# Transformer block with convolution and gated recurrence mixers, Strassen-style feed-forward

A Trainium2 kernel in Tile, and a series of changes to it. Each change is traced through the code, then its result is given.

The kernel runs 640 tokens, one 512-token prompt and eight 16-token streams, through convolution and recurrent heads, an output projection, a gated feed-forward and two norms. Large products split each fp32 operand into a high and a low part and accumulate three matmuls in PSUM, and the feed-forward uses a seven-product block scheme whose down passes follow `DOWN`. The heads' recurrences, most of the norms and the operand preparation are Python generators in `lanes` and `fillers`, which `tick` and `fill` advance between matmuls, while `later` holds deferred PSUM readers. `tc.manual_schedule` names PE, DVE and Activation, so their instructions keep code order. Tile's dependency tracking and the slot counts of the pools order everything else.

## The inputs

The reference program's inputs, by name, type and shape:

~~~text
x_prompt: float32 [1, 512, 2048]
x_sample: float32 [8, 16, 2048]
cache_conv: float32 [1, 8, 30, 1024]
state_hgrn: float32 [1, 8, 8, 128, 128]
w_in: float32 [1, 2048, 6144]
b_in: float32 [1, 6144]
w_dw: float32 [1, 31, 1024]
b_dw: float32 [1, 1024]
conv_norm_g: float32 [1, 1024]
conv_norm_b: float32 [1, 1024]
hg_lower_bounds: float32 [2, 1024]
hg_norm_g: float32 [1, 128]
w_out: float32 [1, 2048, 2048]
ln1_g: float32 [1, 2048]
ln1_b: float32 [1, 2048]
w_gate: float32 [1, 2048, 5632]
w_up: float32 [1, 2048, 5632]
w_down: float32 [1, 5632, 2048]
ln2_g: float32 [1, 2048]
ln2_b: float32 [1, 2048]
~~~

## The kernel

This version passes the check below. Parts that the changes do not touch are left out, as marked.

~~~python
from collections import deque
from contextlib import ExitStack
import numpy as np
import concourse.bass as bass
import concourse.tile as tile
from concourse import mybir
from concourse._compat import with_exitstack
F32 = mybir.dt.float32
F32R = mybir.dt.float32r
U8 = mybir.dt.uint8
AF = mybir.ActivationFunctionType
ALU = mybir.AluOpType
AX = mybir.AxisListType
PSUM = bass.MemoryType.PSUM
P = 128
D = 2048
KD = D // P
NTOK = 640
TH = NTOK // 2
SEQ = 512
NB = 8
LB = 16
CW = 1024
CT = CW // P
TAPS = 31
HIST = TAPS - 1
HEADS = 8
DFF = 5632
FT = DFF // P
QUADS = FT // 2
PAIRS_OUT = KD // 2
DOWN = (1, 2, 6, 7, 4, 5, 3)
EARLY = 20
ALPHA = 2.0 ** 0.25
EPS = 1e-5
DEFER = 4
NORM_AT = 6
PRODUCTS = ((1, 2), (6, 7), (5, 3), (4,))
STORED = ((4,), (6, 7), (5, 3))
BUDGET = 2.5
PER_TRANSFER = 84
SHARE = 0.8
SPARE = 1.8
MIXERS = "c0 c1 h0 c2 h1 c3 c4 h2 c5 h3 c6 c7 h4 h5 h6 h7".split()
LEVELS = (2, 4, 8, 16, 32, 64)
C_BIN = 0
C_WDW = C_BIN + 48
C_BDW = C_WDW + CT * TAPS
C_CNG = C_BDW + CT
C_CNB = C_CNG + CT
C_LB = C_CNB + CT
C_NG = C_LB + 2 * HEADS
# ... lines 53 to 56 left out
NPAR = C_L2B + KD
M_ID = 0
M_ONES = M_ID + P
M_PAIRS = M_ONES + P
M_STREAM = M_PAIRS + P
NCON = M_STREAM + NB
@with_exitstack
def kernel_body(ctx, tc, xT, cacheT, s_in, w_in, w_out, w_last, w_gate, w_up, w_down,
# ... lines 65 to 67 left out
    cp = ctx.enter_context(tc.tile_pool(name="cp", bufs=1))
    wp = ctx.enter_context(tc.tile_pool(name="wp", bufs=3))
    xp = ctx.enter_context(tc.tile_pool(name="xp", bufs=1))
    tp = ctx.enter_context(tc.tile_pool(name="tp", bufs=4))
    sp = ctx.enter_context(tc.tile_pool(name="sp", bufs=2))
    dp = ctx.enter_context(tc.tile_pool(name="dp", bufs=1, space=bass.MemoryType.DRAM))
    pg = ctx.enter_context(tc.tile_pool(name="pg", bufs=2, space=PSUM))
    ph = ctx.enter_context(tc.tile_pool(name="ph", bufs=2, space=PSUM))
    def psg():
        return pg.tile([P, 2, 512], F32, tag="g", name="psg")
    def psd():
        return ph.tile([P, 2, 512], F32, tag="h", name="psd")
    def psh():
        return ph.tile([P, 1024], F32, tag="h", name="psh")
    def tmp(shape=(P, NTOK)):
        return tp.tile(list(shape), F32, tag="tmp", name="tmp")
    ctx.enter_context(tc.manual_schedule(engines={mybir.EngineType.PE, mybir.EngineType.DVE, mybir.EngineType.Activation}))
    mixer = ExitStack()
    hp = mixer.enter_context(tc.tile_pool(name="hp", bufs=1))
    par = cp.tile([P, NPAR], F32, name="par")
    con = cp.tile([P, NCON], F32, name="con")
    msk = cp.tile([P, len(LEVELS), P // 2], U8, name="msk")
    def col(i):
        return par[:, i:i + 1]
# ... lines 92 to 95 left out
    eps = cp.tile([P, 1], F32, name="eps")
    vec.memset(eps, EPS)
    warm = cp.tile([P, 1], F32, name="warm")
    def load_constants():
        nc.sync.dma_start(par, params)
        nc.sync.dma_start(con, consts)
        mraw = hp.tile([P, len(LEVELS), P // 2], F32, tag="s0", name="mraw")
        nc.sync.dma_start(mraw, masks)
        pool.tensor_copy(msk, mraw)
    lanes = []
    fillers = deque()
    credit = [0.0]
    def tick(budget=BUDGET):
        credit[0] = min(credit[0], 0.0) + budget
        for g in list(lanes):
            try:
                credit[0] -= next(g)
            except StopIteration:
                lanes.remove(g)
        for g in list(fillers):
            while credit[0] > 0:
                try:
                    cost = next(g)
                except StopIteration:
                    fillers.remove(g)
                    break
                if cost is None:
                    break
                credit[0] -= cost
    def fill():
        try:
            return next(fillers[0])
        except StopIteration:
            fillers.popleft()
            return 0.0
    def finish(g):
        for _ in g:
            pass
    def part(src, hi, lo, lows=None):
        act.copy(hi, src)
        low = lambda: vec.tensor_tensor(lo, src, hi.bitcast(F32), op=ALU.subtract)
        lows.append(low) if lows is not None else low()
    def columns(w, n=4):
        hi, lo = w
        return [(hi[:, P * q:P * (q + 1)], lo[:, P * q:P * (q + 1)]) for q in range(n)]
# ... lines 141 to 145 left out
    def take(ahead=None):
        if ahead is None:
            ahead = len(rings) - 1
        while (feed or sources) and len(ready) <= ahead:
            if not sources:
                sources.append(feed.popleft()())
            src = sources.popleft()
            n = src.shape[-1]
            hi, lo = (rings[0].tile([P, 512], F32R, tag=tag, name=tag, bufs=3 if rings[0] is wp else 1)[:, :n]
                      for tag in ("hi", "lo"))
            rings.rotate(-1)
            part(src, hi, lo, lows)
            if feed:
                sources.append(feed.popleft()())
            ready.append(columns((hi, lo), n // P))
        while len(lows) > len(ready) - 1:
            lows.popleft()()
        return ready.popleft()
    def settle():
        while lows:
            lows.popleft()()
    def feed_weights(*srcs, offset=2500):
        raws = []
        def width(src):
            return src.shape[-1] * (src.shape[1] if len(src.shape) == 3 else 1)
        def raw():
            if not raws:
                with tc.high_priority(offset=offset):
                    t = wp.tile([P, 1024], F32, tag="raw", name="raw")
# ... lines 175 to 187 left out
    def split(kt, half, src, lows=None):
        t = xp.tile([P, 2, TH], F32R, tag=f"x{kt}_{half}", name="x")
        part(src, t[:, 0], t[:, 1], lows)
        return t[:, 0], t[:, 1]
    background = deque()
    since = [0]
    def mac(out, w, x, start, stop):
        since[0] += 3 * len(x)
        if since[0] >= PER_TRANSFER and background:
            since[0] = 0
            background.popleft()()
        for ps, (xh, xl) in zip(out, x):
            pe.matmul(ps, w[0], xh, start=start, stop=False)
            pe.matmul(ps, w[0], xl, start=False, stop=False)
        for ps, (xh, xl) in zip(out, x):
            pe.matmul(ps, w[1], xh, start=False, stop=stop)
# ... lines 204 to 215 left out
    xs = {}
    def load_x(kt):
        t = tmp()
        with tc.high_priority(offset=5000):
            nc.sync.dma_start(t, xT[:, kt])
        xs[kt] = [split(kt, h, t[:, TH * h:TH * (h + 1)]) for h in range(2)]
# ... lines 222 to 239 left out
    lbt = cp.tile([P, 5 * HEADS], F32, name="lbt")
    lm, e0, e1, lb, oml = (lbt[:, HEADS * i:HEADS * (i + 1)] for i in range(5))
    def lower_bounds():
# ... lines 243 to 251 left out
        vec.tensor_scalar(oml, lb, -1.0, 1.0, op0=ALU.mult, op1=ALU.add)
    def log_rsqrt(dst, v):
        act.activation(dst, v, AF.Ln)
        yield 0.0
        act.activation(dst, dst, AF.Exp, scale=-0.5)
    def newton(dst, v, scr):
        vec.tensor_tensor(scr, dst, dst, op=ALU.mult)
        vec.scalar_tensor_tensor(scr, scr, -0.5, v, op0=ALU.mult, op1=ALU.mult)
        vec.scalar_tensor_tensor(dst, scr, 1.5, dst, op0=ALU.add, op1=ALU.mult)
    def both(ps):
        return ps[:, :, :TH]
    def by_half(t):
        return t.rearrange("p (h n) -> p h n", h=2)
    HALF = QUADS * P
    s_d = {i: [dp.tile([P, HALF], F32, name=f"s{i}_{p}") for p in range(PAIRS_OUT)] for i in (5, 7, 6, 3)}
    def quarter_of(p, r, c):
        return w_down[2 * p + r, :, HALF * c:HALF * (c + 1)]
# ... lines 269 to 280 left out
    def new_mixed(i):
        if i % 2 == 0:
            mixed[i // 2, "pair"] = xp.tile([P, 2, NTOK], F32, tag=f"mx{i // 2}", name="mx")
        mixed[i] = mixed[i // 2, "pair"][:, i % 2]
        return mixed[i]
    def conv_tile(c):
# ... lines 287 to 289 left out
        u = hp.tile([P, HIST + SEQ], F32, tag="u", name="u", bufs=2)
        us = hp.tile([P, NB, HIST + LB], F32, tag="us", name="us", bufs=2)
# ... lines 292 to 295 left out
        def streams(ap):
            return ap.rearrange("p (b l) -> p b l", b=NB)
        def gate():
            act.activation(by_half(cv), both(pb), AF.Sigmoid, bias=col(C_BIN + CT + c))
# ... lines 300 to 334 left out
    csum = sp.tile([P, NTOK], F32, tag="sums", name="csum")
    def conv_sum(c):
        if c == 1:
            vec.tensor_tensor(csum, mixed[0], mixed[1], op=ALU.add)
        elif c > 1:
            vec.tensor_tensor(csum, csum, mixed[c], op=ALU.add)
    def mean_of(t, out, n):
        for i in range(0, n, TH):
            j = i // TH
            pe.matmul(out[:, 512 * j:512 * j + TH], ones, t[:, i:i + TH], start=True, stop=True)
    def conv_norm():
# ... lines 346 to 348 left out
        mv, *spare = [sp.tile([P, NTOK], F32, tag=tag, name="cn") for tag in ("xr", "xr", "sums")]
# ... lines 350 to 362 left out
        mean_of(csum, var, NTOK)
        rs, (v, sc) = csum, spare
        act.activation(by_half(v), by_half_ps(var), AF.Identity, bias=eps, scale=float(D // CW))
        yield from log_rsqrt(rs, v)
        yield 0.0
        newton(rs, v, sc)
        yield 2.2
        for c in range(CT + 2):
            if c < CT:
                vec.tensor_tensor(mixed[c], mixed[c], rs, op=ALU.mult)
            if c > 1:
                vec.tensor_tensor(mixed[c - 2], mixed[c - 2], spare[c % 2], op=ALU.mult)
            if 0 < c <= CT:
                for func, out in ((AF.Sigmoid, spare[(c - 1) % 2]), (AF.Identity, mixed[c - 1])):
                    act.activation(out, mixed[c - 1], func, bias=col(C_CNB + c - 1), scale=col(C_CNG + c - 1))
            yield 1.4
    def by_half_ps(ps):
        return ps.rearrange("p (h n) -> p h n", h=2)[:, :, :TH]
    qm = hp.tile([P, NB, P], F32, name="qm")
    pool.memset(qm, 0.0)
    def silu_from(ps, dst, bias):
        sg = tmp()
        act.activation(by_half(sg), both(ps), AF.Sigmoid, bias=bias)
        vec.scalar_tensor_tensor(by_half(dst), both(ps), bias, by_half(sg), op0=ALU.add, op1=ALU.mult)
    def wide(tag):
        return sp.tile([P, NTOK], F32, tag=tag, name=tag, bufs=1)
    def blk(t, c):
        return t[:, P * c:P * (c + 1)]
    def chunks(t, n):
        return t[:, :P * n].rearrange("p (c t) -> p c t", t=P)
    def transposed(src, dst=None):
        ps = psh()
        for c in range(5):
            pe.transpose(blk(ps, c), blk(src, c), ident)
        if dst is not None:
            act.copy(dst, ps[:, :NTOK])
        return ps
    def head(h, each=None):
        nt = 2 * CT + h
        f, k, q, late = wide("a0"), wide("a1"), wide("a2"), {}
        def out():
            ps = psg()
            return ps, [ps[:, 0, :TH], ps[:, 1, :TH]]
        def forget():
            sf = tmp()
            act.activation(by_half(sf), both(pf), AF.Sigmoid, bias=col(C_BIN + nt + HEADS))
            vec.tensor_scalar(f, sf, oml[:, h:h + 1], lb[:, h:h + 1], op0=ALU.mult, op1=ALU.add)
            vec.tensor_scalar(k, f, -1.0, 1.0, op0=ALU.mult, op1=ALU.add)
            return 0.8
        def query():
            silu_from(pq, q, col(C_BIN + nt))
            lanes.append(recurrence(h, f, k, q, late))
            return 0.8
        def value():
            late["v"] = wide("a4")
            act.activation(by_half(late["v"]), both(pi), AF.Identity, bias=col(C_BIN + nt + 2 * HEADS))
        def output_gate():
            late["g"] = wide("a7")
            silu_from(pgt, late["g"], col(C_BIN + nt + 3 * HEADS))
            return 0.8
# ... lines 423 to 430 left out
    def recurrence(h, f, k, q, late):
        s0 = hp.tile([P, NB, P], F32, tag="s0", name="s0")
        pool.dma_start(s0, s_in[:, h].rearrange("b k v -> k b v"))
        a = wide("a3")
        def upper(t, c, m):
            return blk(t, c).rearrange("p (b two m) -> p b two m", two=2, m=m)[:, :, 1]
        ps = psh()
# ... lines 438 to 443 left out
        for c in range(5):
            odd = blk(q, c).rearrange("p (b two) -> p b two", two=2)[:, :, 1]
            pe.matmul(blk(ps, c)[:, P // 2:], blk(k, c), odd, start=True, stop=True)
        by_pair = a.rearrange("p (c b two) -> p c two b", two=2, b=P // 2)
        for two in range(2):
            vec.tensor_tensor(by_pair[:, :, two], chunks(ps, 5)[:, :, P // 2 * two:P // 2 * (two + 1)],
                              pairs[:, P // 2 * two:P // 2 * (two + 1)].unsqueeze(1).to_broadcast([P, 5, P // 2]),
                              op=ALU.mult)
        tt = hp.tile([P, NTOK], F32, tag="tt", name="tt")
        t = tt[:, :NTOK // 2]
        vec.tensor_tensor(t.unsqueeze(2), fv[:, :, 0:1], fv[:, :, 1:2], op=ALU.mult)
        vec.tensor_tensor(qv[:, :, 0:1], qv[:, :, 0:1], fv[:, :, 0:1], op=ALU.mult)
        vec.tensor_tensor(qv[:, :, 1:2], qv[:, :, 1:2], t.unsqueeze(2), op=ALU.mult)
        off = NTOK // 2
        yield 0.9
        vt, kt = wide("a6"), wide("a5")
        for i, m in enumerate(LEVELS):
            if m == 16:
                transposed(late["v"], vt)
            nblk = 5 if m < LB else 4
            n = P * nblk
            ps = psh()
            for c in range(nblk):
                pe.matmul(ps[:, P // 2 * c:P // 2 * (c + 1)], blk(k, c), upper(q, c, m), start=True, stop=True)
            by_block = {"m": m, "b": P // (2 * m)}
            vec.copy_predicated(
                a[:, :n].rearrange("p (c b two m) -> p c b two m", two=2, **by_block)[:, :, :, 1],
                msk[:, i].rearrange("p (b m) -> p b m", m=m).unsqueeze(1).to_broadcast([P, nblk, P // (2 * m), m]),
                ps[:, :n // 2].rearrange("p (c b m) -> p c b m", **by_block))
            nb = n // (2 * m)
            tv = t[:, :2 * nb].rearrange("p (b two) -> p b two", two=2)
            kv = k[:, :n].rearrange("p (b two m) -> p b two m", two=2, m=m)[:, :, 0]
            qv = q[:, :n].rearrange("p (b two m) -> p b two m", two=2, m=m)[:, :, 1]
            vec.tensor_tensor(kv, kv, tv[:, :, 1:2].to_broadcast([P, nb, m]), op=ALU.mult)
            vec.tensor_tensor(qv, qv, tv[:, :, 0:1].to_broadcast([P, nb, m]), op=ALU.mult)
            t2 = tt[:, off:off + nb]
            off += nb
            vec.tensor_tensor(t2.unsqueeze(2), tv[:, :, 0:1], tv[:, :, 1:2], op=ALU.mult)
            if m == 8:
                t16 = t2
                pool.tensor_copy(stream_blocks(qm), q[:, SEQ:].rearrange("p (b l) -> p b l", b=NB))
            t = t2
            yield 0.3
        t128 = t
        vms = []
        for g in range(2):
            vm = tmp((P, 4, P))
            vec.tensor_tensor(vm, blk(vt, 4).unsqueeze(1).to_broadcast([P, 4, P]),
                               smask[:, 4 * g:4 * g + 4].unsqueeze(2).to_broadcast([P, 4, P]), op=ALU.mult)
            vms.append(vm)
        transposed(k, kt)
        yield -0.5
        pk, pks = psh(), psh()
        for c in range(4):
            pe.matmul(blk(pk, c), blk(kt, c), blk(vt, c), start=True, stop=True)
        st = hp.tile([P, 4, P], F32, tag="st", name="st")
        vec.tensor_copy(st[:, 0], blk(pk, 0))
        for c in range(1, 4):
            vec.scalar_tensor_tensor(st[:, c], st[:, c - 1], t128[:, c:c + 1], blk(pk, c),
                                     op0=ALU.mult, op1=ALU.add)
        pool.dma_start(hg_p[h], st[:, 3])
        for g in range(2):
            pe.matmul(pks[:, 512 * g:512 * (g + 1)], blk(kt, 4), vms[g], start=True, stop=True)
        yield -1.4
        po = psh()
        for c in range(5):
            pe.matmul(blk(po, c), blk(a, c), blk(vt, c), start=True, stop=c == 0)
            if 0 < c < 4:
                pe.matmul(blk(po, c), blk(q, c), st[:, c - 1], start=False, stop=True)
        for b in range(NB):
            pe.matmul(blk(po, 4), qm[:, b], s0[:, b], start=False, stop=b == NB - 1)
        for b in range(NB):
            vec.scalar_tensor_tensor(s0[:, b], s0[:, b], t16[:, 32 + b:33 + b], blk(pks, b),
                                     op0=ALU.mult, op1=ALU.add)
        pool.dma_start(hg_s[:, h].rearrange("b k v -> k b v"), s0)
        sq = tmp()
        act.activation(sq, po[:, :NTOK], AF.Square)
        yield -1.5
        sm = hp.tile([P, 3, 5], F32, tag="sm", name="sm", bufs=2)
        ms, rs, sc = sm[:, 0], sm[:, 1], sm[:, 2]
        vec.tensor_reduce(ms, chunks(sq, 5), AX.X, ALU.add)
        vec.tensor_scalar(ms, ms, 1.0 / P, EPS, op0=ALU.mult, op1=ALU.add)
        act.activation(rs, ms, AF.Sqrt)
        yield 0.8
        vec.reciprocal(rs, rs)
        newton(rs, ms, sc)
        on = tmp()
        vec.tensor_tensor(chunks(on, 5), chunks(po, 5), rs.unsqueeze(2).to_broadcast([P, 5, P]), op=ALU.mult)
        yield 1.2
        pt = transposed(on)
# ... lines 534 to 536 left out
    def stream_blocks(t):
        base = t[:, 0, :LB]
        return bass.AP(base.tensor, base.offset, [list(base.ap[0]), [P + LB, NB], [1, LB]])
    ms = {kt: [None, None] for kt in range(KD)}
    def split_mixed(kt, h):
        ms[kt][h] = split(kt, h, mixed[kt][:, TH * h:TH * (h + 1)])
    def split_early(u):
        for kt in range(4 * u, min(4 * u + 4, KD - 1)):
            split_mixed(kt, 0)
        if u == 0:
            raw = wp.tile([P, 1024], F32, tag="raw", name="raw")
            nc.sync.dma_start(raw[:, :DEFER * P], w_last)
            last_w.extend(hp.tile([P, HIST + SEQ], F32R, tag="u", name="wl", bufs=2) for _ in range(2))
            part(raw[:, :DEFER * P], *(t[:, :DEFER * P] for t in last_w))
    last_w = []
    def split_second():
        for kt in range(KD - 1):
            split_mixed(kt, 1)
            yield 0.8
# ... lines 556 to 588 left out
    def half(t, h):
        return t[:, TH * h:TH * (h + 1)]
    def res_pair(p, h):
        return res[p][:, :, TH * h:TH * (h + 1)]
    def pair_tmp():
        return tmp((P, 2, TH))
    def accumulate(sums, t, first):
        if first:
            vec.tensor_copy(sums, t)
        else:
            vec.tensor_tensor(sums, sums, t, op=ALU.add)
    def project(h, sums):
# ... lines 601 to 603 left out
        for p in range(KD // 2):
            ps = psg()
            xr = sp.tile([P, 2, TH], F32, tag="xr", name="xr")
            pool.dma_start(xr, xT[:, 2 * p:2 * p + 2, TH * h:TH * (h + 1)])
            wait = h == 0 and 2 * p < DEFER
            for j in range(2):
                kt = 0
                while kt < KD - wait:
                    for w in take():
                        mac([ps[:, j, :TH]], w, [ms[kt][h]], kt == 0, kt == KD - 1)
                        kt += 1
                    if kt in (8, KD - wait):
                        tick(SPARE)
                    settle()
            pend.append((p, ps, xr))
            if wait and 2 * p + 2 < DEFER:
                continue
            if wait:
# ... lines 622 to 630 left out
            for p2, ps2, xr2 in pend:
                if h == 0:
                    res[p2] = xp.tile([P, 2, NTOK], F32, tag=f"mx{p2}", name="res")
# ... lines 634 to 637 left out
    def mean_pair(sums, out):
        for j in range(2):
            pe.matmul(out, ones, sums[:, j], start=j == 0, stop=j == 1)
    def across(t):
        return t.unsqueeze(1).to_broadcast([P, 2, TH])
    h_d = [dp.tile([P, 2, NTOK], F32, name=f"h_d{p}") for p in range(KD // 2)]
    PAIRS = [0, 4, 1, 5, 2, 6, 3, 7]
# ... lines 645 to 672 left out
        def run(n=4):
            n = min(n, len(lows))
            for _ in range(n):
                lows.popleft()()
            return 0.45 * n
# ... lines 678 to 715 left out
    def pair_sums():
        return sp.tile([P, 2, TH], F32, tag="sums", name="sums")
# ... lines 718 to 722 left out
    gp = ctx.enter_context(tc.tile_pool(name="gp", bufs=5))
    rings.append(gp)
    KH = KD // 2
# ... lines 726 to 736 left out
    def combined(k, ta, tb, lows):
        m = xp.tile([P, 2, 2, TH], F32R, tag=f"mx{k // 2 + KH // 2 * (k % 2)}", name="t12")
        part(ta, m[:, 0], m[:, 1], lows)
        t1.append((m[:, 0, 0], m[:, 1, 0]))
        t2.append((m[:, 0, 1], m[:, 1, 1]))
        m = sp.tile([P, 2, TH], F32R, tag=f"a{k}", name="t3", bufs=1)
        part(tb[:, 0], m[:, 0], m[:, 1], lows)
        t3.append((m[:, 0], m[:, 1]))
        t4.append(split(k, 1, tb[:, 1], lows))
    later = deque()
    def follow(budget=SHARE):
        spent = 0.0
        while later and spent < budget:
            cost, f = later.popleft()
            f()
            spent += cost
        return spent
# ... lines 754 to 771 left out
        def first():
            act.copy(t[:, 0], ps[:, 0, :TH])
        def second():
            vec.tensor_tensor(t[:, 1], t[:, 0], ps[:, 1, :TH], op=ALU.add)
            pool.dma_start(store, t)
        later.extend([(SHARE, first), (0.4, second)])
        tick()
    def feed_quad(wq, stored):
        for s in range(2):
            a, mixes = {}, {}
            def mix(x, y, op):
                t = gp.tile([P, 512], F32, tag="S", name="S")
                vec.tensor_tensor(t, x, y, op=op)
                return t
            def raw(name, s=s, a=a):
                if not a:
                    with tc.high_priority(offset=2500):
                        for i in range(2):
                            t = wp.tile([P, 1024], F32, tag="raw", name="raw")
                            nc.sync.dma_start(t, wq[s, i])
                            a[f"1{i + 1}"], a[f"2{i + 1}"] = t[:, :512], t[:, 512:]
                return a[name]
            def s1(name, mixes=mixes, raw=raw):
                mixes[1] = mix(raw("21"), raw("22"), ALU.add)
                return raw(name)
            def s2(mixes=mixes, raw=raw):
                mixes[2] = mix(mixes[1], raw("11"), ALU.subtract)
                return mixes[2]
# ... lines 800 to 810 left out
    banks = [psg, psd]
    def quad(stored, c11, c12, c21, c22, upper, lower):
        groups = PRODUCTS if stored is None else STORED
        bank = {}
# ... lines 815 to 821 left out
        def add(out, x, i, op=ALU.add):
            return 0.4, lambda: vec.tensor_tensor(out, x, bank[i], op=op)
# ... lines 824 to 840 left out
    act_d = [dp.tile([P, 2, NTOK], F32, name=f"act_d{j}") for j in range(QUADS)]
    t1_d = [dp.tile([P, 2, TH], F32, name=f"t1_d{jj}") for jj in range(QUADS // 2)]
    t2_d = [dp.tile([P, 2, TH], F32, name=f"t2_d{jj}") for jj in range(QUADS // 2)]
    def swiglu(j):
        stored = early_d[2 * j:2 * j + 2] if 2 * j < EARLY else [None, None]
        g = [sp.tile([P, NTOK], F32, tag="xr", name="gu") for _ in range(2)]
        def silu(e):
            sg = tmp()
            act.activation(sg, g[e], AF.Sigmoid)
            later.append((0.7, lambda: vec.tensor_tensor(g[e], g[e], sg, op=ALU.mult)))
        quad(stored[0], half(g[0], 0), half(g[0], 1), half(g[1], 0), half(g[1], 1),
             lambda: silu(0), lambda: silu(1))
        v = [tmp() for _ in range(2)]
        def store(e):
            vec.tensor_tensor(g[e], g[e], v[e], op=ALU.mult)
            pool.dma_start(act_d[j][:, e], g[e])
        if j == QUADS - 1:
            after.append(begin)
        if j >= QUADS // 2:
            steps = first_sums(j - QUADS // 2)
            between.append(steps)
        quad(stored[1], half(v[0], 0), half(v[0], 1), half(v[1], 0), half(v[1], 1),
             lambda: store(0), lambda: store(1))
    spaces = ([("x", k) for k in (*range(4), *range(8, 12))] + [("a", k) for k in range(4)] +
                   [("y", k) for k in (*range(8, 12), *range(4))] + [("x", k) for k in (*range(4, 8), *range(12, 16))] +
                   [("y", k) for k in (*range(12, 16), *range(4, 8))])
    ops = {i: [] for i in DOWN}
    progress = [-1, 0, 0]
    def space(n):
        kind, k = spaces[n % len(spaces)]
        if kind == "a":
            return sp.tile([P, 2, TH], F32R, tag=f"a{k}", name="b", bufs=1)
        return xp.tile([P, 2, TH], F32R, tag=f"x{k}_{int(kind == 'y')}", name="b")
    def loads(i, jj):
        parts = {1: ("11",), 2: ("21",), "t1": ("12", "11"), 6: ("22", "t1"), 7: ("22", "12"), 4: ("t2", "21"),
                 5: ("t1",), 3: ("22",)}[i]
        if i == 1:
            tags = ["pre", "pre", "a4", "a5", "a6", "a7", "pre", "pre", "tmp", "tmp", "pre"][jj:jj + 1]
        elif i == "t1":
            tags = ["pre", "pre"]
        elif i == 3:
            tags = ["pre", "a4", "pre", "a5"][jj % 4:jj % 4 + 1]
        elif len(parts) == 1:
            tags = [("tmp", "pre")[jj % 4 < 2]]
        else:
            tags = [("pre", "pre"), ("tmp", "tmp"), ("tmp", "tmp")][jj % 3]
        out = []
        for tag, name in zip(tags, parts):
            if tag == "pre":
                t = gp.tile([P, 2, TH], F32, tag="pre", name="pre", bufs=2)
            elif tag == "xr":
                t = sp.tile([P, 2, TH], F32, tag="xr", name="pre2")
            elif tag[0] == "a":
                t = sp.tile([P, 2, TH], F32, tag=tag, name="pre1", bufs=1)
# ... lines 895 to 898 left out
            else:
                src = half3(act_d[jj + QUADS // 2 * (int(name[0]) - 1)], int(name[1]) - 1)
            with tc.high_priority(offset=2500 if i == 1 else 0):
                pool.dma_start(t, src)
            out.append(t)
        return out
    def half3(t, h):
        return t[:, :, TH * h:TH * (h + 1)]
    def prepare(i):
        nth = DOWN.index(i)
        ahead = 4
        got, coming = deque(), deque(range(QUADS // 2))
        spare = len(spaces) // 2 - QUADS // 2
        for jj in range(QUADS // 2):
            while len(got) < ahead and coming:
                got.append(loads(i, coming.popleft()))
            if jj == 0:
                yield None
            t, *others = got.popleft()
            for o in others:
                vec.tensor_tensor(t, t, o, op=ALU.subtract)
                yield 0.85
            while nth and (progress[0] < nth - 1 or jj >= spare and progress[0] == nth - 1 and
                           (progress[1] < PAIRS_OUT - 1 or progress[2] < 4)):
                yield None
            hi, lo = (space(QUADS * nth + 2 * jj + n) for n in range(2))
            act.copy(hi, t)
            if i == 6:
                act.dma_start(t2_d[jj], t)
            yield None
            vec.tensor_tensor(lo, t, hi.bitcast(F32), op=ALU.subtract)
            ops[i].extend((hi[:, e], lo[:, e]) for e in range(2))
            yield 0.85
    def first_sums(jj):
        got = loads("t1", jj)
        yield 0.0
        for _ in range(6):
            yield SHARE
        vec.tensor_tensor(got[0], got[0], got[1], op=ALU.subtract)
        yield 0.85
        pool.dma_start(t1_d[jj], got[0])
    def begin():
        if not fillers:
            fillers.append(prepare(DOWN[0]))
        fill()
    def down_weights(i, p, j, n):
        w = {1: lambda: quarter_of(p, 0, 0), 2: lambda: quarter_of(p, 0, 1), 4: lambda: quarter_of(p, 1, 1)}
        return (w[i]() if i in w else s_d[i][p])[:, P * j:P * (j + n)]
    def runs(i):
        if i == DOWN[0]:
            return [(range(q, q + 4), [(j, min(4, QUADS - j)) for j in range(0, QUADS, 4)]) for q in (0, 4)]
        return [((p,), [(j, min(8, QUADS - j)) for j in range(0, QUADS, 8)]) for p in range(PAIRS_OUT)]
    def feed_down(i):
        for group, turns in runs(i):
            for j, n in turns:
                step = 2 if n == 4 else 1
                for p in group[::step]:
                    feed_weights(*(down_weights(i, p + e, j, n) for e in range(step)))
    acts = []
    early_d = []
    after = []
    for wq, stored in products:
        feed_quad(wq, stored)
    for i in DOWN:
        feed_down(i)
    for i in range(EARLY):
        early_d.append(dp.tile([P, 2, TH], F32, name=f"early{i}"))
        early(early_d[i])
    while lanes:
        tick()
    b22 = [hs[KH + k][1] for k in range(KH)]
    for j in range(QUADS):
        swiglu(j)
    after.clear()
    def quarter(p, r, h):
        return res[p][:, r, TH * h:TH * (h + 1)]
    def down(i, done, between=None):
        nth = DOWN.index(i)
        progress[:] = [nth, 0, 0]
        if i != DOWN[-1]:
            fillers.append(prepare(DOWN[nth + 1]))
        fillers.extend(norms)
        norms.clear()
        bank = {}
        for group, turns in runs(i):
            for p in group:
                if len(group) == 1:
                    bank[p] = one_bank()
                elif p % 2 == 0:
                    pair = bank_pair()
                    bank.update({p: pair[:, 0], p + 1: pair[:, 1]})
            for j0, n in turns:
                for p in group:
                    progress[1] = p
                    if i == DOWN[0] and j0 == 4 * (1 + p % 4):
                        res[p] = xp.tile([P, 2, NTOK], F32, tag=f"mx{p}", name="res")
                        act.dma_start(res[p], h_d[p])
                    j = j0
                    while j < j0 + n:
                        while len(ops[i]) < min(j + 4, QUADS):
                            fill()
                        for w in take():
                            mac([bank[p]], w, [ops[i][j]], j == 0, j == QUADS - 1)
                            j += 1
                        progress[2] = j // 2
                        tick(1.0 - follow())
                        settle()
                        if between is not None and p == PAIRS_OUT - 1:
                            between.popleft()() if between else None
                    if j == QUADS:
                        for q in ([p] if len(group) == 1 else [p - 1, p] if p % 2 else []):
                            later.extend(done(q, bank[q]))
    def bank_pair():
        banks.reverse()
        return banks[0]()[:, :, :TH]
    def one_bank():
        return bank_pair()[:, 0]
    def add(out, x, i=ALU.add, cost=0.5):
        return cost, lambda: vec.tensor_tensor(out, out, x, op=i)
    def twice(x):
        return x.unsqueeze(1).to_broadcast([P, 2, TH])
    def lower(p):
        return res[p][:, 1].rearrange("p (h t) -> p h t", h=2)
    def done1(p, x):
        two = res[p].rearrange("p r (h t) -> p r h t", h=2)
        return [(0.85, lambda r=r, op=op: vec.scalar_tensor_tensor(two[:, r], two[:, r], ALPHA, twice(x),
                                                                   op0=ALU.mult, op1=op))
                for r, op in ((0, ALU.add), (1, ALU.subtract))]
    def done2(p, x):
        return [add(quarter(p, 0, 0), x)]
    def done6(p, x):
        return [add(lower(p), twice(x), cost=0.85), add(quarter(p, 0, 1), x, ALU.subtract)]
    def done7(p, x):
        return [add(lower(p), twice(x), ALU.subtract, cost=0.85)]
    sums0 = []
    def done4(p, x):
        if p == 0:
            sums0.append(sp.tile([P, 2, TH], F32, tag="xr", name="sums0"))
        return [add(quarter(p, 1, 0), x, ALU.subtract),
                (0.85, lambda: accumulate(sums0[0], res_pair(p, 0), p == 0))]
    first = []
    def done5(p, x):
        if p == 0:
            first.append(sp.tile([P, 2, TH], F32, tag="xr", name="first"))
        return [add(quarter(p, 1, 1), x), add(quarter(p, 0, 1), x, ALU.subtract),
                (0.5, lambda: accumulate(first[0][:, 0], quarter(p, 1, 1), p == 0))]
# ... lines 1045 to 1054 left out
    def norm2_first(sums):
# ... lines 1056 to 1060 left out
        for p in range(PAIRS_OUT + 2):
# ... lines 1062 to 1067 left out
            if 0 < p <= PAIRS_OUT:
                squares.append(pair_tmp())
                act.activation(squares[-1], res_pair(p - 1, 0), AF.Square)
            yield 0.85
            yield None
        var = one_bank()
        mean_pair(sums, var)
        t = pair_tmp()
        rs, (v, sc) = sums[:, 0], (t[:, 0], t[:, 1])
        act.activation(v, var, AF.Identity, bias=eps)
        yield from (None for _ in log_rsqrt(rs, v))
        yield None
        newton(rs, v, sc)
        yield 1.2
        for p in range(PAIRS_OUT + 1):
            if p < PAIRS_OUT:
                normed(p, 0, vec, rs)
            if p:
                scaled(p - 1, 0)
            yield 0.85
            yield None
    def norm2(stat, sums, squares):
        m, sq, v, rs = sums[:, 0], sums[:, 1], squares[:, 0], squares[:, 1]
        act.activation(m, stat[0], AF.Copy, scale=-1.0)
        act.activation(sq, stat[0], AF.Square)
        own = (3, 4, 5)
        centre = {}
        def off(p):
            pair = bank_pair()
            for j in range(2):
                pe.matmul(pair[:, j], ident, res_pair(p, 1)[:, j], start=True, stop=False)
                pe.matmul(pair[:, j], ident, m, start=False, stop=True)
            centre[p] = pair
        theirs = deque(p for p in range(PAIRS_OUT) if p not in own)
        for _ in range(3):
            off(theirs.popleft())
        vec.tensor_tensor(v, stat[1], sq, op=ALU.subtract)
        vec.tensor_scalar(v, v, 0.0, EPS, op0=ALU.max, op1=ALU.add)
        for _ in log_rsqrt(rs, v):
            for q in own:
                t = res_pair(q, 1)
                vec.tensor_tensor(t, t, across(m), op=ALU.add)
        newton(rs, v, sq)
        for p in range(PAIRS_OUT):
            r = res_pair(p, 1)
            if p in own:
                vec.tensor_tensor(r, r, across(rs), op=ALU.mult)
            else:
                vec.tensor_tensor(r, centre.pop(p), across(rs), op=ALU.mult)
                if theirs:
                    off(theirs.popleft())
            scaled(p, 1, vec if p in (5, 7) else None)
    def normed(p, h, eng, rs):
        r = res_pair(p, h)
        eng.tensor_tensor(r, r, across(rs), op=ALU.mult)
    def scaled(p, h, second=None):
        r = res_pair(p, h)
        for j in range(2):
            n = 2 * p + j
            g, b = col(C_L2G + n), col(C_L2B + n)
            if j and second is not None:
                second.tensor_scalar(r[:, j], r[:, j], g, b, op0=ALU.mult, op1=ALU.add)
            else:
                act.activation(r[:, j], r[:, j], AF.Identity, bias=b, scale=g)
        nc.sync.dma_start(yT[2 * p:2 * p + 2, :, TH * h:TH * (h + 1)].rearrange("n p t -> p n t"), r)
    follow(1e9)
    norms = []
    for i, done in zip(DOWN, (done1, done2, done6, done7, done4, done5)):
        down(i, done)
        if i == 4:
            follow(1e9)
            norms.append(norm2_first(sums0[0]))
    follow(1e9)
    lanes.append(pivot())
    sums, squares = pair_sums(), pair_sums()
    stat = []
    def total(j, terms, start, stop):
        for i, t in enumerate(terms):
            pe.matmul(stat[0][j], ones, t, start=start and i == 0, stop=stop and i == len(terms) - 1)
    def square(out, x):
        return 0.0, lambda: act.activation(out, x, AF.Square)
    def done3(p, x):
        r = quarter(p, 0, 1)
        if p == PAIRS_OUT - 1:
            last.append((r, x))
            return []
        pair, sq = res_pair(p, 1), pair_tmp()
        return [add(r, x), square(sq, pair), (0.85, lambda: accumulate(sums, pair, p == 0)),
                (0.85, lambda: accumulate(squares, sq, p == 0))]
    last = []
    def most():
        r, sq = quarter(PAIRS_OUT - 1, 1, 1), tmp((P, TH))
        act.activation(warm, eps, AF.Ln)
        act.activation(sq, r, AF.Square)
        def sum_up():
            pair = bank_pair()
            stat.append([pair[:, 0], pair[:, 1]])
            for j, t, partial in ((0, r, sums), (1, sq, squares)):
                total(j, [partial[:, 0], partial[:, 1], t], True, False)
        return sum_up
    rest = []
    down(DOWN[-1], done3, deque([lambda: None, lambda: None, lambda: rest.append(most()),
                                 lambda: None, lambda: rest.pop()()]))
    assert not fillers and not lanes
    (r, x), sq = last[0], tmp((P, TH))
    vec.tensor_tensor(r, r, x, op=ALU.add)
    act.activation(sq, r, AF.Square)
    total(0, [r], False, True)
    total(1, [sq], False, True)
    norm2(stat[0], sums, squares)
def _layout(inp):
    f = lambda a: np.ascontiguousarray(a)
    x = np.concatenate([inp["x_prompt"].reshape(SEQ, D), inp["x_sample"].reshape(NB * LB, D)], axis=0)
    def tiles(w):
        n = w.shape[1] // P
        return f(w.reshape(2, 8, P, n, P).transpose(3, 2, 0, 1, 4).reshape(n, P, 2, 1024))
    def quads(w):
        return f(w.reshape(2, 2, 4, P, QUADS, 2, P).transpose(4, 1, 0, 3, 5, 2, 6).reshape(QUADS, 2, 2, P, 1024))
    def cols(v):
        return v.reshape(-1, P).T
    wd = inp["w_dw"][0].reshape(TAPS, CT, P).transpose(2, 1, 0).reshape(P, CT * TAPS)
    params = np.concatenate([
        cols(inp["b_in"][0]), wd, cols(inp["b_dw"][0]), cols(inp["conv_norm_g"][0]), cols(inp["conv_norm_b"][0]),
        cols(inp["hg_lower_bounds"]), cols(inp["hg_norm_g"][0]), cols(inp["ln1_g"][0]), cols(inp["ln1_b"][0]),
        cols(inp["ln2_g"][0]), cols(inp["ln2_b"][0])], axis=1)
    con = np.zeros((P, NCON), np.float32)
    i = np.arange(P)
    con[i, M_ID + i] = 1.0
    con[:, M_ONES:M_ONES + P] = 1.0 / D
    for j in range(2):
        t = 2 * np.arange(P // 2) + j
        con[t, M_PAIRS + P // 2 * j + t // 2] = 1.0
        con[t - j, M_PAIRS + P // 2 * j + t // 2] = 1.0
    con[i, M_STREAM + i // LB] = 1.0
    msk = np.zeros((P, len(LEVELS), P // 2), np.float32)
    for j, m in enumerate(LEVELS):
        t = i.reshape(-1, 2, m)[:, 1].reshape(1, -1)
        msk[:, j] = (i[:, None] // (2 * m) == t // (2 * m)) & ((i[:, None] // m) % 2 == 0)
    return {
        "xT": f(x.reshape(NTOK, KD, P).transpose(2, 1, 0)),
        "cacheT": f(inp["cache_conv"][0].reshape(NB, HIST, CT, P).transpose(2, 3, 0, 1)),
        "s_in": f(inp["state_hgrn"][0]),
        "w_in": tiles(inp["w_in"][0]),
        "w_out": tiles(inp["w_out"][0]),
        "w_last": f(inp["w_out"][0][(KD - 1) * P:, :DEFER * P]),
        "w_gate": quads(inp["w_gate"][0]),
        "w_up": quads(inp["w_up"][0]),
        "w_down": f(inp["w_down"][0].reshape(FT, P, KD, P).transpose(2, 1, 0, 3).reshape(KD, P, FT * P)),
        "params": f(params),
        "consts": con,
        "masks": msk,
    }
_OUTS = [("yT", (KD, P, NTOK)), ("conv_p", (CT, P, HIST)), ("hg_p", (HEADS, P, P)),
         ("conv_s", (CT, P, NB * HIST)), ("hg_s", (NB, HEADS, P, P))]
def kernel(**inputs):
# ... lines 1223 to 1226 left out
    args = [nc.dram_tensor(n, a.shape, mybir.dt.from_np(a.dtype), kind="ExternalInput").ap()
            for n, a in arrays.items()]
    args += [nc.dram_tensor("o_" + n, s, F32, kind="ExternalOutput").ap() for n, s in _OUTS]
# ... lines 1230 to 1241 left out
~~~

## The check

Each version is built for the chip and then run in the instruction-level simulator with its race detector on. The run must end, and the outputs must be finite and agree with the reference within bounds. A version can fail by a data race (a PSUM bank conflict among them), a semaphore race, a deadlock, NaN or inf, wrong values, a read of memory that it has not written, or a refusal by the build. The simulator fills memory that was never written with NaN and refuses most reads of bytes that still belong to an earlier tile. Tile gives a tile its slot at its first write; tiles of one tag take their slots in the order in which the code first writes them, while other ready work may be reordered; a deadlock over slots is found when the kernel is built.

## Change 1, to the kernel above

~~~diff
--- before.py
+++ after.py
@@ -503,7 +503,8 @@
                                      op0=ALU.mult, op1=ALU.add)
         pool.dma_start(hg_p[h], st[:, 3])
         for g in range(2):
-            pe.matmul(pks[:, 512 * g:512 * (g + 1)], blk(kt, 4), vms[g], start=True, stop=True)
+            rows = slice(P // 2 * g, P // 2 * (g + 1))
+            pe.matmul(pks[:, 512 * g:512 * (g + 1)], blk(kt, 4)[rows], vm[rows], start=True, stop=True)
         yield -1.4
         po = psh()
         for c in range(5):
~~~

The two matmuls that fill `pks` now contract 64 rows each, taking one half of the rows of `blk(kt, 4)` and of `vm` instead of all rows with `vms[g]`. Two things are to be checked: whether the rows each matmul leaves out contribute nothing to its four streams, and whether `vm[rows]` holds the `vt` rows masked for the streams of that half of `pks`.

`_layout` sets `con[i, M_STREAM + i // LB] = 1.0`, and `LB` is 16, so row i of the stream mask marks only stream i // 16. Rows 0 to 63 belong to streams 0 to 3 and rows 64 to 127 to streams 4 to 7. With `vms[g]` masked by columns `4 * g` to `4 * g + 3`, the 64 rows that matmul g now leaves out were zero. Contracting 64 rows loses nothing.

`vm` is a name that `for g in range(2):` binds twice. After that loop it names only the second tile, masked by columns 4 to 7. At g of 1, `vm[64:128]` holds streams 4 to 7 as wanted. At g of 0, `vm[0:64]` holds rows of streams 0 to 3 under the mask of streams 4 to 7, which is zero everywhere.

So `pks[:, 0:512]` is all zeros. For b from 0 to 3 the update of `s0[:, b]` adds `blk(pks, b)`, and only the old state scaled by `t16` remains. `pool.dma_start(hg_s[:, h].rearrange("b k v -> k b v"), s0)` stores it; `po` reads `s0` before the update, so the fault shows in `hg_s`.

Verdict: it gives wrong values.

Result: the version gave wrong values.

~~~text
output 0 (1, 512, 2048): relative error 1.977e-06 (under 2e-2 is asked for); farthest at (0, 445, 775): 32.123722076416016 for 32.123958587646484
output 1 (8, 16, 2048): relative error 1.882e-06 (under 2e-2 is asked for); farthest at (0, 10, 912): -33.263431549072266 for -33.2631950378418
output 2 (1, 1, 30, 1024): relative error 9.116e-07 (under 2e-2 is asked for); farthest at (0, 0, 21, 867): 1.6274797916412354 for 1.6274751424789429
output 3 (1, 1, 8, 128, 128): relative error 1.460e-06 (under 2e-2 is asked for); farthest at (0, 0, 7, 85, 120): 1.4469232559204102 for 1.4469143152236938
output 4 (1, 8, 30, 1024): relative error 6.841e-07 (under 2e-2 is asked for); farthest at (0, 5, 29, 837): 2.6404378414154053 for 2.6404316425323486
[cut]
~~~

## Change 2, to the kernel above

~~~diff
--- before.py
+++ after.py
@@ -42,6 +42,7 @@
 SHARE = 0.8
 SPARE = 1.8
 MIXERS = "c0 c1 h0 c2 h1 c3 c4 h2 c5 h3 c6 c7 h4 h5 h6 h7".split()
+STRIP = 2 * LB
 LEVELS = (2, 4, 8, 16, 32, 64)
 C_BIN = 0
 C_WDW = C_BIN + 48
@@ -380,6 +381,9 @@
         return ps.rearrange("p (h n) -> p h n", h=2)[:, :, :TH]
     qm = hp.tile([P, NB, P], F32, name="qm")
     pool.memset(qm, 0.0)
+    parity = hp.tile([P, 2], F32, name="parity")
+    def strip(g):
+        return slice(STRIP * g, STRIP * (g + 1))
     def silu_from(ps, dst, bias):
         sg = tmp()
         act.activation(by_half(sg), both(ps), AF.Sigmoid, bias=bias)
@@ -463,13 +467,16 @@
             nblk = 5 if m < LB else 4
             n = P * nblk
             ps = psh()
+            rows = m if 2 * m == P else P
             for c in range(nblk):
-                pe.matmul(ps[:, P // 2 * c:P // 2 * (c + 1)], blk(k, c), upper(q, c, m), start=True, stop=True)
+                pe.matmul(ps[:rows, P // 2 * c:P // 2 * (c + 1)], blk(k, c)[:, :rows], upper(q, c, m),
+                          start=True, stop=True)
             by_block = {"m": m, "b": P // (2 * m)}
             vec.copy_predicated(
-                a[:, :n].rearrange("p (c b two m) -> p c b two m", two=2, **by_block)[:, :, :, 1],
-                msk[:, i].rearrange("p (b m) -> p b m", m=m).unsqueeze(1).to_broadcast([P, nblk, P // (2 * m), m]),
-                ps[:, :n // 2].rearrange("p (c b m) -> p c b m", **by_block))
+                a[:rows, :n].rearrange("p (c b two m) -> p c b two m", two=2, **by_block)[:, :, :, 1],
+                msk[:rows, i].rearrange("p (b m) -> p b m", m=m).unsqueeze(1)
+                .to_broadcast([rows, nblk, P // (2 * m), m]),
+                ps[:rows, :n // 2].rearrange("p (c b m) -> p c b m", **by_block))
             nb = n // (2 * m)
             tv = t[:, :2 * nb].rearrange("p (b two) -> p b two", two=2)
             kv = k[:, :n].rearrange("p (b two m) -> p b two m", two=2, m=m)[:, :, 0]
@@ -485,12 +492,11 @@
             t = t2
             yield 0.3
         t128 = t
-        vms = []
-        for g in range(2):
-            vm = tmp((P, 4, P))
-            vec.tensor_tensor(vm, blk(vt, 4).unsqueeze(1).to_broadcast([P, 4, P]),
-                               smask[:, 4 * g:4 * g + 4].unsqueeze(2).to_broadcast([P, 4, P]), op=ALU.mult)
-            vms.append(vm)
+        if h == 0:
+            vec.tensor_reduce(parity, smask.rearrange("p (g two) -> p two g", two=2), AX.X, ALU.add)
+        vm = tmp((P, 2, P))
+        vec.tensor_tensor(vm, blk(vt, 4).unsqueeze(1).to_broadcast([P, 2, P]),
+                          parity.unsqueeze(2).to_broadcast([P, 2, P]), op=ALU.mult)
         transposed(k, kt)
         yield -0.5
         pk, pks = psh(), psh()
@@ -502,16 +508,18 @@
             vec.scalar_tensor_tensor(st[:, c], st[:, c - 1], t128[:, c:c + 1], blk(pk, c),
                                      op0=ALU.mult, op1=ALU.add)
         pool.dma_start(hg_p[h], st[:, 3])
-        for g in range(2):
-            pe.matmul(pks[:, 512 * g:512 * (g + 1)], blk(kt, 4), vms[g], start=True, stop=True)
+        for g in range(P // STRIP):
+            pe.matmul(pks[:, 256 * g:256 * (g + 1)], blk(kt, 4)[strip(g)], vm[strip(g)], start=True, stop=True)
         yield -1.4
         po = psh()
         for c in range(5):
             pe.matmul(blk(po, c), blk(a, c), blk(vt, c), start=True, stop=c == 0)
             if 0 < c < 4:
                 pe.matmul(blk(po, c), blk(q, c), st[:, c - 1], start=False, stop=True)
-        for b in range(NB):
-            pe.matmul(blk(po, 4), qm[:, b], s0[:, b], start=False, stop=b == NB - 1)
+        for j in range(2):
+            for g in range(P // STRIP):
+                b = 2 * g + j
+                pe.matmul(blk(po, 4)[strip(g)], qm[:, b, strip(g)], s0[:, b], start=False, stop=j == 1)
         for b in range(NB):
             vec.scalar_tensor_tensor(s0[:, b], s0[:, b], t16[:, 32 + b:33 + b], blk(pks, b),
                                      op0=ALU.mult, op1=ALU.add)
~~~

Stream products in `recurrence` now run on 32-row strips with a two-column `parity` mask, and the last level computes only the first 64 rows of its scores. Two things are to be checked: whether the strip matmuls into `blk(po, 4)` add to the `a` product on every row, and whether the four `pks` matmuls, two to a bank, leave each stream its own sum.

`blk(po, 4)` is columns 512 to 639, in the second bank of `po`. The matmul of `blk(a, c)` at c of 4 is the only one with `start=True` in that bank, and it writes all 128 rows. Each strip matmul has `start=False`, contracts all 128 rows of `qm[:, b, strip(g)]` and writes rows 32g to 32g + 31, where streams 2g and 2g + 1 lie. Every row adds to its `a` product.

For `pks`, matmul g contracts SBUF rows 32g to 32g + 31, so the four are four different row tiles of the array. Each writes 256 fp32 columns, 1 KiB, on all 128 partitions. A bank is 2 KiB, so g of 0 and 1 share the first bank.

The loop issues them back to back on PE, and the second reads the same `kt` and `vm` tiles that the first had to wait for, so no wait parts them. The Trainium skill's PSUM page says that different row tiles cannot access one bank at the same time and that software must order them. `parity` picks the right streams, but these two writes collide.

Verdict: it fails with a data race.

Result: the version failed with a data race.

~~~text
PsumBankConflict: PSUM bank conflict (core 0): PE WRITE(psh_1570) and the earlier PE WRITE(psh_1570) both use PSUM bank 6, partitions 0-31, and nothing orders them: the earlier instruction is PE instruction #868 and engine PE is only synchronized with PE instructions through #839. PSUM collision: two Tensor Engine matmuls from different row tiles (stationary operands at SBUF partitions 0 and 32, tiling mode 32x128) write the same PSUM bank quadrant (partitions 0-127 and 0-127) without ordering. The PE array runs different row tiles of one tiling mode concurrently; on trn2 this is NRT error 1004 (PSUM_COLLISION) at 4 or more fp32 columns per matmul and silently wrong sums at 1-2 columns. Order the two with a semaphore wait, or put them on different banks. (neuron-cc's scheduler fences such pairs, in a pass concourse does not run; Tile serializes the accesses to each PSUM bank.)
[cut]
~~~

## Change 3, to the kernel above

~~~diff
--- before.py
+++ after.py
@@ -865,7 +865,7 @@
                    [("y", k) for k in (*range(8, 12), *range(4))] + [("x", k) for k in (*range(4, 8), *range(12, 16))] +
                    [("y", k) for k in (*range(12, 16), *range(4, 8))])
     ops = {i: [] for i in DOWN}
-    progress = [-1, 0, 0]
+    progress = [-1, 0]
     def space(n):
         kind, k = spaces[n % len(spaces)]
         if kind == "a":
@@ -918,8 +918,8 @@
             for o in others:
                 vec.tensor_tensor(t, t, o, op=ALU.subtract)
                 yield 0.85
-            while nth and (progress[0] < nth - 1 or jj >= spare and progress[0] == nth - 1 and
-                           (progress[1] < PAIRS_OUT - 1 or progress[2] < 4)):
+            while nth and (progress[0] < nth - 1 or progress[0] == nth - 1 and
+                           progress[1] < min(jj - spare + 2, QUADS // 2)):
                 yield None
             hi, lo = (space(QUADS * nth + 2 * jj + n) for n in range(2))
             act.copy(hi, t)
@@ -946,7 +946,7 @@
         return (w[i]() if i in w else s_d[i][p])[:, P * j:P * (j + n)]
     def runs(i):
         if i == DOWN[0]:
-            return [(range(q, q + 4), [(j, min(4, QUADS - j)) for j in range(0, QUADS, 4)]) for q in (0, 4)]
+            return [(range(PAIRS_OUT), [(j, min(4, QUADS - j)) for j in range(0, QUADS, 4)])]
         return [((p,), [(j, min(8, QUADS - j)) for j in range(0, QUADS, 8)]) for p in range(PAIRS_OUT)]
     def feed_down(i):
         for group, turns in runs(i):
@@ -981,16 +981,18 @@
         norms.clear()
         bank = {}
         for group, turns in runs(i):
-            for p in group:
-                if len(group) == 1:
-                    bank[p] = one_bank()
-                elif p % 2 == 0:
-                    pair = bank_pair()
-                    bank.update({p: pair[:, 0], p + 1: pair[:, 1]})
             for j0, n in turns:
                 for p in group:
-                    progress[1] = p
-                    if i == DOWN[0] and j0 == 4 * (1 + p % 4):
+                    if j0 == 0 and len(group) == 1:
+                        bank[p] = one_bank()
+                    elif j0 == 0 and p % 2 == 0:
+                        if p == 4:
+                            follow(1e9)
+                        pair = bank_pair()
+                        bank.update({p: pair[:, 0], p + 1: pair[:, 1]})
+                    if nth == 0 and p == 0 and j0 == 8:
+                        fillers.append(prepare(DOWN[1]))
+                    if nth == 0 and j0 == 4 * (1 + p // 2):
                         res[p] = xp.tile([P, 2, NTOK], F32, tag=f"mx{p}", name="res")
                         act.dma_start(res[p], h_d[p])
                     j = j0
@@ -1000,7 +1002,8 @@
                         for w in take():
                             mac([bank[p]], w, [ops[i][j]], j == 0, j == QUADS - 1)
                             j += 1
-                        progress[2] = j // 2
+                        if p == PAIRS_OUT - 1:
+                            progress[1] = j // 2
                         tick(1.0 - follow())
                         settle()
                         if between is not None and p == PAIRS_OUT - 1:
@@ -1086,37 +1089,44 @@
                 scaled(p - 1, 0)
             yield 0.85
             yield None
-    def norm2(stat, sums, squares):
-        m, sq, v, rs = sums[:, 0], sums[:, 1], squares[:, 0], squares[:, 1]
-        act.activation(m, stat[0], AF.Copy, scale=-1.0)
-        act.activation(sq, stat[0], AF.Square)
-        own = (3, 4, 5)
-        centre = {}
-        def off(p):
-            pair = bank_pair()
-            for j in range(2):
-                pe.matmul(pair[:, j], ident, res_pair(p, 1)[:, j], start=True, stop=False)
-                pe.matmul(pair[:, j], ident, m, start=False, stop=True)
-            centre[p] = pair
-        theirs = deque(p for p in range(PAIRS_OUT) if p not in own)
-        for _ in range(3):
-            off(theirs.popleft())
-        vec.tensor_tensor(v, stat[1], sq, op=ALU.subtract)
+    def norm2(h, stat, sums, squares):
+        m, v, sc = sums[:, 0], sums[:, 1], squares[:, 0]
+        rs = squares[:, 1]
+        act.copy(m, stat[0])
+        vec.scalar_tensor_tensor(sc, m, -1.0, m, op0=ALU.mult, op1=ALU.mult)
+        vec.tensor_tensor(v, sc, stat[1], op=ALU.add)
         vec.tensor_scalar(v, v, 0.0, EPS, op0=ALU.max, op1=ALU.add)
-        for _ in log_rsqrt(rs, v):
-            for q in own:
-                t = res_pair(q, 1)
-                vec.tensor_tensor(t, t, across(m), op=ALU.add)
-        newton(rs, v, sq)
-        for p in range(PAIRS_OUT):
-            r = res_pair(p, 1)
-            if p in own:
-                vec.tensor_tensor(r, r, across(rs), op=ALU.mult)
-            else:
-                vec.tensor_tensor(r, centre.pop(p), across(rs), op=ALU.mult)
-                if theirs:
-                    off(theirs.popleft())
-            scaled(p, 1, vec if p in (5, 7) else None)
+        yield from log_rsqrt(rs, v)
+        mine = (0, 2, 3, 5, 6, 7)
+        if h == 0:
+            yield 0.0
+        else:
+            for p in (1, 4):
+                centred(p, h, pool, m)
+            for p in mine[:3]:
+                centred(p, h, vec, m)
+        newton(rs, v, sc)
+        if h == 0:
+            for p in range(KD // 2 + 1):
+                if p < KD // 2:
+                    centred(p, h, vec, m)
+                    normed(p, h, vec, rs)
+                if p:
+                    scaled(p - 1, h)
+                yield 1.4
+            return
+        for p in (1, 4):
+            normed(p, h, pool, rs)
+        for i, p in enumerate(mine):
+            if i + 3 < len(mine):
+                centred(mine[i + 3], h, vec, m)
+            normed(p, h, vec, rs)
+            scaled(p, h, vec if p in (5, 7) else None)
+            if p in (2, 5):
+                scaled(p - 1, h)
+    def centred(p, h, eng, m):
+        r = res_pair(p, h)
+        eng.tensor_tensor(r, r, across(m), op=ALU.subtract)
     def normed(p, h, eng, rs):
         r = res_pair(p, h)
         eng.tensor_tensor(r, r, across(rs), op=ALU.mult)
@@ -1130,7 +1140,6 @@
             else:
                 act.activation(r[:, j], r[:, j], AF.Identity, bias=b, scale=g)
         nc.sync.dma_start(yT[2 * p:2 * p + 2, :, TH * h:TH * (h + 1)].rearrange("n p t -> p n t"), r)
-    follow(1e9)
     norms = []
     for i, done in zip(DOWN, (done1, done2, done6, done7, done4, done5)):
         down(i, done)
@@ -1174,7 +1183,9 @@
     act.activation(sq, r, AF.Square)
     total(0, [r], False, True)
     total(1, [sq], False, True)
-    norm2(stat[0], sums, squares)
+    lanes.append(norm2(1, stat[0], sums, squares))
+    while lanes:
+        tick()
 def _layout(inp):
     f = lambda a: np.ascontiguousarray(a)
     x = np.concatenate([inp["x_prompt"].reshape(SEQ, D), inp["x_sample"].reshape(NB * LB, D)], axis=0)
~~~

The first down pass covers all eight pairs at once, `progress` and the waits in `prepare` change, and `norm2` becomes a generator that centres with elementwise engines. Two things are to be checked: whether every `psg` or `psd` tile has its readers in `later` issued before `bank_pair()` reuses its slot, and whether `down` queues exactly one `prepare` for each product in `DOWN`.

`bank_pair()` alternates `psd` and `psg`, two slots each, so four tiles for eight pairs fill all four slots. Under `if p == 4:`, `follow(1e9)` empties `later` before the third and fourth are taken. Those two meet no pending reader.

`down` keeps `if i != DOWN[-1]:`, which queues `prepare(DOWN[nth + 1])` at `nth` 0. The new `if nth == 0 and p == 0 and j0 == 8:` queues `prepare(DOWN[1])` again, so product 2 has two generators. With `ahead = 4`, four successive `jj` take two `pre` and two `tmp` tiles. `pre` has two slots, both held by loads that the first issued ahead, so the second's load for `jj` 0 waits on a copy that the first has yet to issue.

Activation keeps code order and halts at the second's `act.copy(hi, t)` for `jj` 0, whose `t` is that load and which the code issues before the first's copy. Its output, `space(22)`, is blocked as well: it has one slot, holding the first's operand until `down(2)` multiplies it for pair 7. Behind it stand copies that would free `pre`, `tmp` and the three `raw` slots, weights for the rest of `down(1)` among them. PE needs those before `down(2)`: the circle closes. `ops[2]` would also receive 44 entries for 22, but the slots block at build.

Verdict: it deadlocks.

Result: the version deadlocked.

~~~text
DeadlockException: Deadlock detected!
Tile pre1_27675 (needed by I-27676, InstDMACopy from kernel.py::902) is waiting for a slot of tag 'a4' of pool 'sp' (bufs=1); all of that tag's slots are held by pre1_27587.
Tile pre1_27773 (needed by I-27774, InstDMACopy from kernel.py::902) is waiting for a slot of tag 'a5' of pool 'sp' (bufs=1); all of that tag's slots are held by pre1_27591.
Tile pre_23431 (needed by I-23432, InstDMACopy from kernel.py::902) is waiting for a slot of tag 'pre' (without tag= or offset=, a tile's tag is its name) of pool 'gp' (bufs=2); all of that tag's slots are held by pre_23401, pre_23426.
[cut]
~~~

## Change 4, to the kernel above

~~~diff
--- before.py
+++ after.py
@@ -42,6 +42,7 @@
 SHARE = 0.8
 SPARE = 1.8
 MIXERS = "c0 c1 h0 c2 h1 c3 c4 h2 c5 h3 c6 c7 h4 h5 h6 h7".split()
+STRIP = 2 * LB
 LEVELS = (2, 4, 8, 16, 32, 64)
 C_BIN = 0
 C_WDW = C_BIN + 48
@@ -380,6 +381,9 @@
         return ps.rearrange("p (h n) -> p h n", h=2)[:, :, :TH]
     qm = hp.tile([P, NB, P], F32, name="qm")
     pool.memset(qm, 0.0)
+    turn = hp.tile([P, NB // 2], F32, name="turn")
+    def strip(g):
+        return slice(STRIP * g, STRIP * (g + 1))
     def silu_from(ps, dst, bias):
         sg = tmp()
         act.activation(by_half(sg), both(ps), AF.Sigmoid, bias=bias)
@@ -463,13 +467,16 @@
             nblk = 5 if m < LB else 4
             n = P * nblk
             ps = psh()
+            rows = m if 2 * m == P else P
             for c in range(nblk):
-                pe.matmul(ps[:, P // 2 * c:P // 2 * (c + 1)], blk(k, c), upper(q, c, m), start=True, stop=True)
+                pe.matmul(ps[:rows, P // 2 * c:P // 2 * (c + 1)], blk(k, c)[:, :rows], upper(q, c, m),
+                          start=True, stop=True)
             by_block = {"m": m, "b": P // (2 * m)}
             vec.copy_predicated(
-                a[:, :n].rearrange("p (c b two m) -> p c b two m", two=2, **by_block)[:, :, :, 1],
-                msk[:, i].rearrange("p (b m) -> p b m", m=m).unsqueeze(1).to_broadcast([P, nblk, P // (2 * m), m]),
-                ps[:, :n // 2].rearrange("p (c b m) -> p c b m", **by_block))
+                a[:rows, :n].rearrange("p (c b two m) -> p c b two m", two=2, **by_block)[:, :, :, 1],
+                msk[:rows, i].rearrange("p (b m) -> p b m", m=m).unsqueeze(1)
+                .to_broadcast([rows, nblk, P // (2 * m), m]),
+                ps[:rows, :n // 2].rearrange("p (c b m) -> p c b m", **by_block))
             nb = n // (2 * m)
             tv = t[:, :2 * nb].rearrange("p (b two) -> p b two", two=2)
             kv = k[:, :n].rearrange("p (b two m) -> p b two m", two=2, m=m)[:, :, 0]
@@ -485,12 +492,11 @@
             t = t2
             yield 0.3
         t128 = t
-        vms = []
-        for g in range(2):
-            vm = tmp((P, 4, P))
-            vec.tensor_tensor(vm, blk(vt, 4).unsqueeze(1).to_broadcast([P, 4, P]),
-                               smask[:, 4 * g:4 * g + 4].unsqueeze(2).to_broadcast([P, 4, P]), op=ALU.mult)
-            vms.append(vm)
+        if h == 0:
+            vec.tensor_tensor(turn, smask[:, :NB // 2], smask[:, NB // 2:], op=ALU.add)
+        vm = tmp((P, NB // 2, P))
+        vec.tensor_tensor(vm, blk(vt, 4).unsqueeze(1).to_broadcast([P, NB // 2, P]),
+                          turn.unsqueeze(2).to_broadcast([P, NB // 2, P]), op=ALU.mult)
         transposed(k, kt)
         yield -0.5
         pk, pks = psh(), psh()
@@ -503,7 +509,8 @@
                                      op0=ALU.mult, op1=ALU.add)
         pool.dma_start(hg_p[h], st[:, 3])
         for g in range(2):
-            pe.matmul(pks[:, 512 * g:512 * (g + 1)], blk(kt, 4), vms[g], start=True, stop=True)
+            rows = slice(P // 2 * g, P // 2 * (g + 1))
+            pe.matmul(pks[:, 512 * g:512 * (g + 1)], blk(kt, 4)[rows], vm[rows], start=True, stop=True)
         yield -1.4
         po = psh()
         for c in range(5):
~~~

Each `pks` matmul now contracts 64 rows of one `vm`, masked by a four-column `turn` built at head 0, and the last level computes only 64 score rows. Two things are to be checked: whether `turn` selects stream `4 * g + s` in column `s` within each half's rows, and whether rows 64 to 127 of `a` need nothing from the level with `m` of 64.

Row i of the stream mask has its single one in column i // 16. `vec.tensor_tensor(turn, smask[:, :NB // 2], smask[:, NB // 2:], op=ALU.add)` folds columns 4 to 7 onto 0 to 3, so `turn[i, s]` is one where (i // 16) mod 4 equals s. Half g holds rows of streams 4g to 4g + 3, so column s picks stream `4 * g + s` alone and its sum lands in `blk(pks, 4 * g + s)`. The halves are different row tiles, yet each fills 512 fp32 columns, one whole 2 KiB bank, so they never share a bank. Head 0 joins `lanes` first and writes `turn` on DVE before a later head reads it.

At `m` of 64, `_layout` sets the mask only where `(i[:, None] // m) % 2 == 0`, so rows 64 to 127 are zero and the predicated copy changed nothing there. Those rows of `a` already hold the two `by_pair` writes, which cover every column. The matmul still contracts all 128 rows of `k`, and the copy reads only `ps[:rows]`, so the unwritten rows of `ps` have no reader.

Verdict: it passes the check.

Result: the version passed the check.
